# Attention phase: rebalancing the stick-breaking pipeline across ScalarE, VectorE and GpSimd, with triple-buffered stages, a PSUM zero operand for the scan, and output splitting straight from PSUM

A Trainium2 kernel in raw Bass, reviewed for correctness before it was run.

## The reference

~~~python
import jax, jax.numpy as jnp
from jax import lax
import numpy as np
D_MODEL = 1024
BATCH = 1
SEQ = 2048
DEPTH = 1
DEC_BATCH = 1
DEC_SEQ = 32
PAST_LEN = 1024
CHUNK = 64
MIX_WIDTH = D_MODEL
SB_WIDTH = MIX_WIDTH // 2
SB_HEAD_DIM = 64
SB_HEADS = SB_WIDTH // SB_HEAD_DIM
POOL_WIDTH = MIX_WIDTH - SB_WIDTH
POOL_WINDOWS = (2, 4, 8, 16)
POOL_GROUPS = len(POOL_WINDOWS)
POOL_GC = POOL_WIDTH // POOL_GROUPS
POOL_HIST = max(POOL_WINDOWS) - 1
IN_WIDTH = 3 * SB_WIDTH + POOL_WIDTH
D_FF = -(-8 * D_MODEL // (3 * 256)) * 256
Q_BLOCK = 128
ALPHA = (2 * DEPTH) ** 0.25
BETA = (8 * DEPTH) ** -0.25
LN_EPS = 1e-5
kernel_name = "stickbreak_pool_hybrid_stream_step"
def _layer_norm(x, g, b):
    xf = x.astype(jnp.float32)
    mu = jnp.mean(xf, axis=-1, keepdims=True)
    var = jnp.mean(jnp.square(xf - mu), axis=-1, keepdims=True)
    return ((xf - mu) * lax.rsqrt(var + LN_EPS) * g.astype(jnp.float32) + b.astype(jnp.float32)).astype(x.dtype)
def _sb_block(qb, qpos, k, v, kpos):
    z = jnp.einsum('bqhd,bkhd->bhqk', qb.astype(jnp.float32), k.astype(jnp.float32)) * (SB_HEAD_DIM ** -0.5)
    mask = kpos[None, :] < qpos[:, None]
    log_beta = jax.nn.log_sigmoid(z)
    log_1m = jnp.where(mask, log_beta - z, 0.0)
    after = lax.cumsum(log_1m, axis=3, reverse=True) - log_1m
    a = jnp.where(mask, jnp.exp(log_beta + after), 0.0)
    return jnp.einsum('bhqk,bkhd->bqhd', a, v.astype(jnp.float32))
def _stick_breaking(q, k, v, q_start):
    B, T, H, dh = q.shape
    qbs = min(Q_BLOCK, T)
    nblk = T // qbs
    qpos = q_start + jnp.arange(T, dtype=jnp.int32)
    kpos = jnp.arange(k.shape[1], dtype=jnp.int32)
    qs = q.reshape(B, nblk, qbs, H, dh).transpose(1, 0, 2, 3, 4)
    ps = qpos.reshape(nblk, qbs)
    out = lax.map(lambda a: _sb_block(a[0], a[1], k, v, kpos), (qs, ps))
    return out.transpose(1, 0, 2, 3, 4).reshape(B, T, H * dh)
def _pool_mix(u, hist, start_pos, pool_w, pool_scale):
    B, T, C = u.shape
    ue = jnp.concatenate([hist.astype(jnp.float32), u.astype(jnp.float32)], axis=1)
    csum = jnp.concatenate([jnp.zeros((B, 1, C), jnp.float32), jnp.cumsum(ue, axis=1)], axis=1)
    pos = start_pos + jnp.arange(T, dtype=jnp.int32)
    P = POOL_HIST
    diffs = []
    for g, w in enumerate(POOL_WINDOWS):
        lo_c, hi_c = g * POOL_GC, (g + 1) * POOL_GC
        hi = csum[:, P + 1:P + 1 + T, lo_c:hi_c]
        lo = csum[:, P + 1 - w:P + 1 - w + T, lo_c:hi_c]
        cnt = jnp.minimum(w, pos + 1).astype(jnp.float32)[None, :, None]
        diffs.append((hi - lo) / cnt - ue[:, P:, lo_c:hi_c])
    d = jnp.stack(diffs, axis=2)
    y = jnp.einsum('btgc,gcd->btgd', d, pool_w.astype(jnp.float32)).reshape(B, T, C)
    y = y * pool_scale.astype(jnp.float32)
    return y.astype(u.dtype), ue[:, -P:].astype(u.dtype)
def _layer(x, k_hist, v_hist, pool_hist, start_pos, w_in, pool_w, pool_scale, w_out,
           ln1_g, ln1_b, w_gate, w_up, w_down, ln2_g, ln2_b):
    B, T, _ = x.shape
    h = x @ w_in
    q = h[..., :SB_WIDTH].reshape(B, T, SB_HEADS, SB_HEAD_DIM)
    k = h[..., SB_WIDTH:2 * SB_WIDTH].reshape(B, T, SB_HEADS, SB_HEAD_DIM)
    v = h[..., 2 * SB_WIDTH:3 * SB_WIDTH].reshape(B, T, SB_HEADS, SB_HEAD_DIM)
    u = h[..., 3 * SB_WIDTH:]
    k_all = jnp.concatenate([k_hist.astype(k.dtype), k], axis=1)
    v_all = jnp.concatenate([v_hist.astype(v.dtype), v], axis=1)
    a_out = _stick_breaking(q, k_all, v_all, start_pos).astype(x.dtype)
    p_out, new_pool = _pool_mix(u, pool_hist, start_pos, pool_w, pool_scale)
    mix = jnp.concatenate([a_out, p_out], axis=-1) @ w_out
    x1 = _layer_norm(ALPHA * x + mix, ln1_g, ln1_b)
    ffn = (jax.nn.silu(x1 @ w_gate) * (x1 @ w_up)) @ w_down
    y = _layer_norm(ALPHA * x1 + ffn, ln2_g, ln2_b)
    return y, k, v, new_pool
def setup_inputs(seed: int = 0) -> dict:
    key = jax.random.key(seed)
    ks = jax.random.split(key, 16)
    f32 = jnp.float32
    nrm = lambda k_, s: jax.random.normal(k_, s, f32)
    col_scale = jnp.concatenate([jnp.ones((2 * SB_WIDTH,), f32), jnp.full((SB_WIDTH,), BETA, f32),
                                 jnp.ones((POOL_WIDTH,), f32)])
    return {
        "x_prompt": nrm(ks[0], (BATCH, SEQ, D_MODEL)),
        "x_sample": nrm(ks[1], (DEC_BATCH, DEC_SEQ, D_MODEL)),
        "cache_k": nrm(ks[2], (DEC_BATCH, PAST_LEN, SB_HEADS, SB_HEAD_DIM)),
        "cache_v": nrm(ks[3], (DEC_BATCH, PAST_LEN, SB_HEADS, SB_HEAD_DIM)) * BETA,
        "state_pool": nrm(ks[4], (DEC_BATCH, POOL_HIST, POOL_WIDTH)),
        "w_in": nrm(ks[5], (D_MODEL, IN_WIDTH)) * (D_MODEL ** -0.5) * col_scale[None, :],
        "pool_w": nrm(ks[6], (POOL_GROUPS, POOL_GC, POOL_GC)) * (POOL_GC ** -0.5),
        "pool_scale": 1.0 + 0.02 * nrm(ks[7], (POOL_WIDTH,)),
        "w_out": nrm(ks[8], (MIX_WIDTH, D_MODEL)) * (MIX_WIDTH ** -0.5) * BETA,
        "ln1_g": 1.0 + 0.02 * nrm(ks[9], (D_MODEL,)),
        "ln1_b": 0.02 * nrm(ks[10], (D_MODEL,)),
        "w_gate": nrm(ks[11], (D_MODEL, D_FF)) * (D_MODEL ** -0.5),
        "w_up": nrm(ks[12], (D_MODEL, D_FF)) * (D_MODEL ** -0.5) * BETA,
        "w_down": nrm(ks[13], (D_FF, D_MODEL)) * (D_FF ** -0.5) * BETA,
        "ln2_g": 1.0 + 0.02 * nrm(ks[14], (D_MODEL,)),
        "ln2_b": 0.02 * nrm(ks[15], (D_MODEL,)),
    }
def reference(x_prompt, x_sample, cache_k, cache_v, state_pool, w_in, pool_w, pool_scale, w_out,
              ln1_g, ln1_b, w_gate, w_up, w_down, ln2_g, ln2_b):
    Bp = x_prompt.shape[0]
    yp = x_prompt
    ys = x_sample
    for _ in range(DEPTH):
        k_hist0 = jnp.zeros((Bp, 0, SB_HEADS, SB_HEAD_DIM), x_prompt.dtype)
        pool_hist0 = jnp.zeros((Bp, POOL_HIST, POOL_WIDTH), x_prompt.dtype)
        yp, k_p, v_p, pool_p = _layer(yp, k_hist0, k_hist0, pool_hist0, 0, w_in, pool_w, pool_scale, w_out,
                                      ln1_g, ln1_b, w_gate, w_up, w_down, ln2_g, ln2_b)
        ys, k_s, v_s, pool_s = _layer(ys, cache_k, cache_v, state_pool, cache_k.shape[1], w_in, pool_w,
                                      pool_scale, w_out, ln1_g, ln1_b, w_gate, w_up, w_down, ln2_g, ln2_b)
    return (yp, ys, k_p, v_p, pool_p, k_s, v_s, pool_s)
_drawn_inputs = setup_inputs
def setup_inputs(seed=0):
    import zlib
    import numpy as np
    out = dict(_drawn_inputs(seed))
    spreads = {}
    factors = {'cache_k': 20.968,
     'pool_scale': 22.05,
     'ln1_g': 2.813,
     'ln1_b': 2.873,
     'ln2_g': 8.238,
     'ln2_b': 8.231,
     'cache_v': 4.312}
    for name, (base, spread) in spreads.items():
        noise = np.random.default_rng([zlib.crc32(name.encode()), seed]).standard_normal(out[name].shape)
        drawn = base * np.exp(spread * noise) if base else spread * noise
        out[name] = __import__('jax').numpy.asarray(drawn.astype(out[name].dtype))
    for name, factor in factors.items():
        out[name] = (out[name] * factor).astype(out[name].dtype)
    return out
~~~

## The kernel before

This version passed the check below.

Parts that the change does not touch are left out, as marked.

~~~python
from collections import namedtuple
from contextlib import ExitStack, contextmanager
import concourse.bass as bass
from concourse import mybir
F32 = mybir.dt.float32
F32R = mybir.dt.float32r
ALU = mybir.AluOpType
ACT = mybir.ActivationFunctionType
P = 128
D = 1024
KD = D // P
SEQ = 2048
DEC = 32
TOK = SEQ + DEC
PT = SEQ // P
PAST = 1024
CT = PAST // P
SBW = 512
HEADS = 8
HD = 64
HC = SBW // P
WINDOWS = (2, 4, 8, 16)
HIST = 15
FF = 2816
FC = FF // P
ALPHA = 2.0 ** 0.25
EPS = 1e-5
PRIME = 96
NEG = -(2.0 ** 100)
TB = 416
NB = TOK // TB
Item = namedtuple("Item", "head tile key0 width first last group starts_group ends_group")
ITEMS = [Item(u, q, 512 * c, 512 if c < q // 4 else (q % 4 + 1) * P, c == q // 4, c == 0,
              PT // 4 * u + q // 4, q % 4 == 0 and c == q // 4, q % 4 == 3 and c == 0)
         for u in range(2) for q in range(PT) for c in range(q // 4, -1, -1)]
NI = len(ITEMS) // 2
# ... lines 37 to 40 left out
def build(nc, x_prompt, x_sample, cache_k, cache_v, state_pool, w_in, pool_w, pool_scale, w_out,
# ... lines 42 to 56 left out
    qT_d = nc.dram_tensor("qT_scratch", [2, SBW, TOK], F32R).ap()
    kT_d = nc.dram_tensor("kT_scratch", [2, SBW, TOK], F32R).ap()
    kcT_d = nc.dram_tensor("kcT_scratch", [2, SBW, PAST], F32R).ap()
    mixT_d = nc.dram_tensor("mixT_scratch", [2, D, TOK], F32R).ap()
    x1_d = nc.dram_tensor("x1_scratch", [TOK, D], F32).ap()
    top = ExitStack()
    used = []
    def sem(n):
        used.append(nc.alloc_semaphore(name=n))
        return used[-1]
    @contextmanager
    def phase():
        with ExitStack() as ctx:
# ... lines 70 to 75 left out
            for x in used:
                nc.release_semaphore(x)
            used.clear()
    def sb(ctx, n, shape, dt=F32):
        return ctx.enter_context(nc.sbuf_tensor(n, shape, dt))
    with top:
        passed = nc.alloc_semaphore(name="passed")
        bank = [top.enter_context(nc.psum_tensor(f"bank{i}", [P, 512], F32)) for i in range(8)]
# ... lines 84 to 127 left out
def transpose_inputs(nc, sem, sb, passed, bank, ident, xp, xs, ck, xT, kcT_d):
    NX, NK = 4, 2
    with ExitStack() as mem:
# ... lines 131 to 146 left out
        with nc.Block() as block:
            @block.sync
            def _(sp):
                def load_x(t, u, times, rows):
                    sp.wait_ge(turned, t - NX + 1 + PRIME)
                    sp.sem_inc(passed, 1)
                    if rows == P:
                        sp.dma_start(xin[u][:], xp[bass.ds(t * P, P), :]).then_inc(x_loaded[u], 16)
                    else:
                        sp.dma_start(xin[u][0:DEC, :], xs).then_inc(x_loaded[u], 16)
                def load_k(t, u, times):
                    sp.wait_ge(k_turned, t - NK + 1 + PRIME)
                    sp.sem_inc(passed, 1)
                    sp.dma_start(kin[u][:], ck[bass.ds(t * P, P), :]).then_inc(k_loaded[u], 16)
                tiles(sp, load_x, load_k)
            @block.tensor
# ... lines 163 to 186 left out
            def _(act):
# ... lines 188 to 194 left out
                def hi_k(t, u, times):
                    act.wait_ge(k_turned, t + 1 + PRIME)
                    act.wait_ge(stored[u], 32 * times)
                    act.activation(of_keys(u, 0), bank[4 + u][:], ACT.Copy).then_inc(k_hi, 1)
                tiles(act, hi_x, hi_k)
            @block.vector
# ... lines 201 to 214 left out
            def _(pool):
                with pool.Fori(0, CT // NK) as i:
                    for u in range(NK):
                        pool.wait_ge(k_lo, NK * i + u + 1 + PRIME)
                        pool.sem_inc(passed, 1)
                        for j in range(2):
                            pool.dma_start(r32(kcT_d[j].rearrange("(c p) t -> p c t", p=P)
                                               [:, :, bass.ds((NK * i + u) * P, P)]),
                                           r32(kparts[u][:, j, :, :])).then_inc(stored[u], 16)
                for u in range(NK):
                    pool.wait_ge(stored[u], 32 * CT // NK)
def project(nc, ctx, sem, sb, passed, bank, ident, xT, w_in, sp_in, pool_w, pool_scale,
            qT_d, kT_d, mixT_d, kp_out, vp_out, ks_out, vs_out, pp_out, ps_out):
    PAD = 16
    UW = PAD + SEQ + PAD + DEC
# ... lines 230 to 257 left out
    N_ST = {"q": 2, "k": 4, "v": 2, "u": 4}
    def st_before(kind, c):
        return 16 * (sum(N_ST[k] * 4 for k in "qkvu"[:"qkvu".index(kind)]) + N_ST[kind] * c)
    NBT = 5
    LW = PAD + TB + PAD
# ... lines 263 to 265 left out
    U = 4 * NB
# ... lines 267 to 273 left out
    with nc.Block() as block:
        @block.sync
        def _(sp):
            def load(n):
                sp.wait_ge(w_lo, n + PRIME)
                sp.sem_inc(passed, 1)
                sp.dma_start(wraw[:], wv[:, :, bass.ds(n * P, P)]).then_inc(w_loaded, 16)
            sp.wait_ge(pre_done, 1)
            sp.dma_start(hist_in[1:1 + HIST, :], sp_in).then_inc(pre_loaded, 16)
# ... lines 283 to 287 left out
            def store_parts(n, dst, row):
                sp.wait_ge(parts_lo, n + 1 + PRIME)
                sp.sem_inc(passed, 1)
                for j in range(2):
                    sp.dma_start(r32(dst[j, bass.ds(row, P), :]), r32(parts[:, j, :])).then_inc(stored, 16)
            with sp.Fori(0, 2) as i:
                for u in range(2):
                    load(2 * i + u + 2)
                    store_parts(2 * i + u, qT_d, (2 * i + u) * P)
            with sp.Fori(0, 2) as i:
                for u in range(2):
# ... lines 299 to 303 left out
                    sp.dma_start(kp_out.rearrange("(t p) c -> p t c", p=P)[:, :, bass.ds(c * P, P)],
                                 nat3[:, 0:PT, :]).then_inc(stored, 16)
                    sp.dma_start(ks_out[:, bass.ds(c * P, P)], nat3[0:DEC, PT, :]).then_inc(stored, 16)
            with sp.Fori(0, 2) as i:
                for u in range(2):
# ... lines 309 to 312 left out
                    sp.dma_start(vp_out.rearrange("(t p) c -> p t c", p=P)[:, :, bass.ds(c * P, P)],
                                 nat3[:, 0:PT, :]).then_inc(stored, 16)
                    sp.dma_start(vs_out[:, bass.ds(c * P, P)], nat3[0:DEC, PT, :]).then_inc(stored, 16)
            for c in range(4):
                if c < 2:
                    load(c + 14)
                sp.wait_ge(hist_done, 2 + 2 * (c + 1))
                sp.dma_start(pp_out[:, c * P:(c + 1) * P], tails[P - HIST:P, 0, :]).then_inc(stored, 16)
                sp.dma_start(ps_out[:, c * P:(c + 1) * P], tails[DEC - HIST:DEC, 1, :]).then_inc(stored, 16)
                sp.wait_ge(pooled_lo, NB * (c + 1))
                for j in range(2):
                    sp.dma_start(r32(mixT_d[j, SBW + c * P:SBW + (c + 1) * P, :]), r32(parts[:, j, :]))\
                      .then_inc(stored, 16)
            sp.wait_ge(stored, st_before("u", 4))
            sp.sem_inc(passed, 1)
        @block.scalar
        def _(act):
            for x in (w_hi, col_done):
                act.sem_inc(x, PRIME)
            def split_w(n, u):
                act.wait_ge(w_loaded, 16 * (n + 1))
                act.wait_ge(mm_done, NB * (n - 1) + PRIME)
                act.activation(whi[u][:], wraw[:], ACT.Copy).then_inc(w_hi, 1)
            def columns(n, u, scale):
                for b in range(NB):
                    act.wait_ge(mm_done, NB * n + b + 1 + PRIME)
                    act.activation(col[u][:, b * TB:(b + 1) * TB], bank[(NB * u + b) % 2][:, 0:TB],
                                   ACT.Copy, scale=scale).then_inc(col_done, 1)
            split_w(0, 0)
            with act.Fori(0, 2) as i:
# ... lines 343 to 364 left out
            for j in range(U + 3):
                c, b = divmod(j, NB)
                n = 12 + c
                if j < U:
                    act.wait_ge(mm_done, NB * n + b + 1 + PRIME)
                    if c > 0:
                        act.wait_ge(d_done, NB * (c - 1) + min(b + 2, NB))
                    if c > 0 and b == NB - 1:
                        act.wait_ge(hist_turned, c + 1)
# ... lines 374 to 376 left out
                if 0 <= j - 1 < U:
# ... lines 378 to 380 left out
                    if k >= 2:
                        act.wait_ge(pooled_done, k - 1)
                    act.activation(d_parts[k % 2][0][:, 0:w], d_t[:, 0:w], ACT.Copy).then_inc(d_hi, 1)
                if 0 <= j - 3 < U:
                    k = j - 3
# ... lines 386 to 398 left out
        def _(pe):
# ... lines 400 to 419 left out
            def to_natural(m0, n, u, par):
                for b in range(NBT):
                    last_tile = min(4 * b + 4, 17)
                    pe.wait_ge(col_done, NB * n + min(NB, last_tile * P // TB + 1) + PRIME)
                    pe.wait_ge(nat_done, m0 + b - 1 + PRIME)
                    for t in range(4 * b, last_tile):
# ... lines 426 to 438 left out
            for j in range(U + 2):
# ... lines 440 to 442 left out
                if b == 0 and c > 0:
                    pe.wait_ge(col_done, NB * (12 + c) + PRIME)
                    pe.wait_ge(hist_done, 2 * c)
                    pe.transpose(bank[6][:, 0:P], col[0][:, PAD + SEQ - P:PAD + SEQ], ident[:, :])
                    pe.transpose(bank[6][0:DEC, P:2 * P], col[0][:, S0:S0 + DEC], ident[:, :]).then_inc(hist_turned, 1)
                if j >= 2:
                    k = j - 2
# ... lines 450 to 458 left out
        def _(pool):
            pool.sem_inc(parts_hi, PRIME)
            pool.memset(hist_in, 0.0).then_inc(pre_done, 1)
            def hi_parts(n, u, base_st, c):
                pool.wait_ge(col_done, NB * (n + 1) + PRIME)
                pool.sem_inc(passed, 1)
                pool.wait_ge(stored, base_st)
                pool.sem_inc(passed, 1)
                pool.tensor_copy(parts[:, 0, 0:TOK], col[u][:, 0:TOK]).then_inc(parts_hi, 1)
            with pool.Fori(0, 2) as i:
                for u in range(2):
# ... lines 470 to 475 left out
            for k in range(U):
                c, b = divmod(k, NB)
                pool.wait_ge(pooled_out, k + 1)
                if b == 0:
                    pool.wait_ge(stored, st_before("u", c))
                at = slice(b * TB, (b + 1) * TB)
                pool.tensor_copy(parts[:, 0, at], pooled[k % 2]).then_inc(pooled_hi, 1)
                pool.wait_ge(pooled_hi, k + 1)
                pool.tensor_tensor(parts[:, 1, at], pooled[k % 2], r32(parts[:, 0, at]), ALU.subtract)\
                    .then_inc(pooled_lo, 1)
        @block.vector
        def _(dve):
# ... lines 488 to 494 left out
            def split_w(n, u):
                dve.wait_ge(w_hi, n + 1 + PRIME)
                dve.tensor_tensor(wlo[u][:], wraw[:], r32(whi[u][:]), ALU.subtract).then_inc(w_lo, 1)
            def lo_parts(n, u):
                dve.wait_ge(parts_hi, n + 1 + PRIME)
                dve.tensor_tensor(parts[:, 1, 0:TOK], col[u][:, 0:TOK], r32(parts[:, 0, 0:TOK]),
                                  ALU.subtract).then_inc(parts_lo, 1)
            def natural(m0, par, base_st):
                dve.wait_ge(stored, base_st)
                for b in range(NBT):
                    dve.wait_ge(nat_turned, m0 + b + 1 + PRIME)
# ... lines 506 to 530 left out
            with dve.Fori(0, 2) as i:
                for u in range(2):
                    c = 2 * i + u
                    split_w(c + 9, 1 - u)
                    natural(NBT * (c + 4), NBT * u, 32 * c + st_before("v", 0))
            dve.wait_ge(stored, st_before("u", 0))
            dve.wait_ge(nat_turned, NBT * 8 + PRIME)
            dve.memset(col[0][:, 0:PAD], 0.0)
            for j in range(U + 1):
                c, b = divmod(j, NB)
                n = 12 + c
                if j >= 1:
# ... lines 543 to 545 left out
                    dve.tensor_tensor(d_parts[k % 2][1][:, 0:w], d_t[:, 0:w], r32(d_parts[k % 2][0][:, 0:w]),
                                      ALU.subtract).then_inc(d_lo, 1)
                if j < U:
                    if b == 0:
# ... lines 550 to 569 left out
                if b == 1 and c > 0 or j == U:
                    done = c if j < U else 4
                    dve.wait_ge(hist_turned, done + 1)
                    if done > 1:
                        dve.wait_ge(stored, st_before("u", done - 1))
                    dve.tensor_copy(tails[:, 0, :], bank[6][:, 0:P]).then_inc(hist_done, 1)
                    dve.tensor_copy(tails[0:DEC, 1, :], bank[6][0:DEC, P:2 * P]).then_inc(hist_done, 1)
def attend(nc, ctx, sem, sb, passed, bank, ident, ident_r, mask_r, maskd_r, cv, qT_d, kT_d, kcT_d, vp_out, vs_out,
           mixT_d, w_out, wo):
    N = len(ITEMS)
    G = 2 * PT // 4 + 1
    OB = 3
    assert N % 12 == 0 and G % OB == 0
    KW = PAST + P
    k_st = [[sb(ctx, f"k_st{u}{j}", [P, SEQ], F32R) for j in range(2)] for u in range(2)]
    q_st = [sb(ctx, f"q_st{u}", [P, SEQ], F32R) for u in range(2)]
    v_st = [sb(ctx, f"v_st{u}", [P, PT, HD]) for u in range(2)]
    ks = [sb(ctx, f"ks{j}", [P, 2, KW], F32R) for j in range(2)]
    qs = sb(ctx, "qs", [P, 2, P], F32R)
    vs = sb(ctx, "vs", [P, 2, KW // P, HD])
    beta = [sb(ctx, f"beta{b}", [P, 512]) for b in range(3)]
    rest, a_t, aT = ([sb(ctx, f"{n}{b}", [P, 512]) for b in range(2)] for n in ("rest", "a_t", "aT"))
    left = [sb(ctx, f"left{b}", [P, SEQ + 1]) for b in range(2)] + [sb(ctx, "left_sample", [P, KW + 1])]
    o_t = [sb(ctx, f"o_t{b}", [HD, 512]) for b in range(OB)]
    oparts = [sb(ctx, f"oparts{b}", [HD, 2, 512], F32R) for b in range(OB)]
    wraw = sb(ctx, "wo_raw", [P, D])
    wo_loaded, wo_hi, wo_lo = sem("wo_loaded"), sem("wo_hi"), sem("wo_lo")
    loaded = [sem(f"a_loaded{u}") for u in range(2)]
    sample_loaded, zeroed, strips_filled = sem("a_sample_loaded"), sem("a_zeroed"), sem("a_strips_filled")
    z_done, beta_done, rest_done, left_done, turn_done, aT_done, av_done = (
        sem(f"a_{n}") for n in ("z", "beta", "rest", "left", "turn", "aT", "av"))
    a_done = [sem("a_even"), sem("a_odd")]
    o_done, opart_done = sem("a_o"), sem("a_opart")
    stored = [sem(f"a_stored{b}") for b in range(OB)]
    Z_BANK, T_BANK, O_BANK = 0, 4, 6
    NZ = 4
    AT_BETA, AT_LEFT, AT_A, AT_TURN, AT_OUT, AT_V, AT_O = 1, 2, 3, 4, 5, 6, 7
    STEPS = N + AT_O
    def z_bank(n):
        return bank[Z_BANK + n % NZ][:, 0:ITEMS[n].width]
    def half_count(n, i):
        return N // 2 * i + n // 2 + 1
    def strip(n):
        return left[2 if ITEMS[n].head == 2 else ITEMS[n].tile % 2]
    def group_end(n):
        return 0 <= n < N and ITEMS[n].ends_group
    with nc.Block() as block:
        @block.sync
        def _(sp):
            with sp.Fori(0, HEADS // 2) as i:
                for u in range(2):
                    sp.wait_ge(av_done, N * (i - 1) + NI * (u + 1) + PRIME)
                    sp.sem_inc(passed, 1)
                    row = (2 * i + u) * HD
# ... lines 624 to 632 left out
                sp.wait_ge(zeroed, 4)
                sp.wait_ge(av_done, N * i + PRIME)
                sp.sem_inc(passed, 1)
                for h in range(2):
# ... lines 637 to 646 left out
                    sp.dma_start(vs[:, h, 0:CT, :], cv.rearrange("(t p) c -> p t c", p=P)[:, :, bass.ds(row, HD)])\
                      .then_inc(sample_loaded, 16)
                    sp.dma_start(vs[0:DEC, h, CT, :], vs_out[:, bass.ds(row, HD)]).then_inc(sample_loaded, 16)
        @block.tensor
        def _(pe):
            for x in (z_done, turn_done, av_done):
                pe.sem_inc(x, PRIME)
            with pe.Fori(0, HEADS // 2) as i:
                def scores(n):
# ... lines 656 to 658 left out
                    if it.head == 2 and it.first:
                        pe.wait_ge(sample_loaded, 16 * 24 * (i + 1))
                    pe.wait_ge(rest_done, N * i + n - NZ + 1 + PRIME)
                    keys = slice(it.key0, it.key0 + it.width)
                    if it.head < 2:
                        queries = q_st[it.head][:, it.tile * P:(it.tile + 1) * P]
                        terms = [(queries, k_st[it.head][j][:, keys]) for j in range(2)]
                    else:
                        terms = [(qs[:, h, :], ks[j][:, h, keys]) for h in range(2) for j in range(2)]
                    for k, (queries, right) in enumerate(terms):
                        if it.first and k == len(terms) - 1:
                            pe.matmul(z[:, it.width - P:it.width], ident_r[:], (mask_r if it.head < 2 else maskd_r)[:],
                                      start=False, stop=False, skip_group_check=True)
                        m = pe.matmul(z, queries, right, start=k == 0, stop=k == len(terms) - 1)
                    m.then_inc(z_done, 1)
                def turn(n):
                    pe.wait_ge(a_done[n % 2], half_count(n, i) + PRIME)
                    pe.wait_ge(aT_done, N * i + n - 1 + PRIME)
                    for b in range(ITEMS[n].width // P):
                        m = pe.transpose(bank[T_BANK + n % 2][:, b * P:(b + 1) * P],
                                         a_t[n % 2][:, b * P:(b + 1) * P], ident[:, :])
                    m.then_inc(turn_done, 1)
                def values(n):
                    it = ITEMS[n]
                    pe.wait_ge(aT_done, N * i + n + 1 + PRIME)
                    g = it.group
                    if it.starts_group:
                        pe.wait_ge(o_done, G * i + (g if g in (0, G - 1) else g - 1) + PRIME)
                    for b in range(it.width // P):
                        start, stop = it.first and b == 0, it.last and b == it.width // P - 1
                        t = it.key0 // P + b
                        if it.head < 2:
                            m = pe.matmul(bank[O_BANK + g % 2][0:HD, (it.tile % 4) * P:(it.tile % 4 + 1) * P],
                                          v_st[it.head][:, t, :], aT[n % 2][:, b * P:(b + 1) * P],
                                          start=start, stop=stop)
                        else:
                            for h in range(2):
                                m = pe.matmul(bank[O_BANK + h][0:HD, 0:DEC], vs[:, h, t, :],
                                              aT[n % 2][:, b * P + h * DEC:b * P + (h + 1) * DEC],
                                              start=start, stop=stop)
                    m.then_inc(av_done, 1)
                for s in range(STEPS):
                    if 0 <= s - AT_V < N:
                        values(s - AT_V)
                    if 0 <= s - AT_TURN < N:
                        turn(s - AT_TURN)
                    if s < N:
                        scores(s)
        @block.scalar
        def _(act):
            for x in (beta_done, rest_done, o_done):
                act.sem_inc(x, PRIME)
            with act.Fori(0, HEADS // 2) as i:
                for s in range(STEPS + 1):
                    n = s - AT_BETA
                    if 0 <= n < N:
                        w = ITEMS[n].width
                        act.wait_ge(z_done, N * i + n + 1 + PRIME)
                        act.wait_ge(a_done[(n - 3) % 2], half_count(n - 3, i) + PRIME)
                        act.activation(beta[n % 3][:, 0:w], z_bank(n), ACT.Sigmoid).then_inc(beta_done, 1)
                        act.wait_ge(left_done, N * i + n - 1 + PRIME)
                        act.activation(rest[n % 2][:, 0:w], z_bank(n), ACT.Sigmoid, scale=-1.0).then_inc(rest_done, 1)
                    n = s - AT_O
                    if group_end(n):
                        g = ITEMS[n].group
                        act.wait_ge(av_done, N * i + n + 1 + PRIME)
                        act.wait_ge(opart_done, 2 * (G * i + g - OB + 1) + PRIME)
                        if g < G - 1:
                            m = act.activation(o_t[g % OB][:], bank[O_BANK + g % 2][0:HD, :], ACT.Copy)
                        else:
                            for h in range(2):
                                m = act.activation(o_t[g % OB][:, h * DEC:(h + 1) * DEC],
                                                   bank[O_BANK + h][0:HD, 0:DEC], ACT.Copy)
                        m.then_inc(o_done, 1)
        @block.vector
        def _(dve):
            for x in (left_done, aT_done, a_done[1]):
                dve.sem_inc(x, PRIME)
            dve.memset(r32(qs[:]), 0.0).then_inc(zeroed, 1)
            dve.memset(vs[:, :, CT, :], 0.0).then_inc(zeroed, 1)
            for j in range(2):
                dve.memset(r32(ks[j][:, :, PAST:KW]), 0.0).then_inc(zeroed, 1)
            for x in left:
                dve.memset(x[:], 1.0).then_inc(strips_filled, 1)
            dve.wait_ge(strips_filled, len(left))
            with dve.Fori(0, HEADS // 2) as i:
                for s in range(STEPS):
                    n = s - AT_LEFT
                    if 0 <= n < N:
                        w, at = ITEMS[n].width, ITEMS[n].key0
                        dve.wait_ge(rest_done, N * i + n + 1 + PRIME)
                        if ITEMS[n].first:
                            for m in (n - 2, n - 3):
                                dve.wait_ge(a_done[m % 2], half_count(m, i) + PRIME)
                        else:
                            dve.wait_ge(left_done, N * i + n + PRIME)
                        back = rest[n % 2][:, 0:w][:, ::-1]
                        dve.tensor_tensor_scan(strip(n)[:, at:at + w][:, ::-1], back, back,
                                               1.0 if ITEMS[n].first else strip(n)[:, at + w:at + w + 1],
                                               ALU.mult, ALU.min).then_inc(left_done, 1)
                    n = s - AT_A
                    if 0 <= n < N and n % 2 == 1:
                        w, at = ITEMS[n].width, ITEMS[n].key0
                        dve.wait_ge(left_done, N * i + n + 1 + PRIME)
                        dve.wait_ge(turn_done, N * i + n - 1 + PRIME)
                        dve.tensor_tensor(a_t[1][:, 0:w], beta[n % 3][:, 0:w], strip(n)[:, at + 1:at + w + 1],
                                          ALU.mult).then_inc(a_done[1], 1)
                    n = s - AT_OUT
                    if 0 <= n < N:
                        w = ITEMS[n].width
                        dve.wait_ge(turn_done, N * i + n + 1 + PRIME)
                        dve.wait_ge(av_done, N * i + n - 1 + PRIME)
                        dve.tensor_copy(aT[n % 2][:, 0:w], bank[T_BANK + n % 2][:, 0:w]).then_inc(aT_done, 1)
        @block.gpsimd
        def _(pool):
            for x in (a_done[0], opart_done, wo_hi, wo_lo):
                pool.sem_inc(x, PRIME)
            with pool.Fori(0, HEADS // 2) as i:
                def outputs(g, stage):
                    w = 512 if g < G - 1 else 2 * DEC
                    out, parts = o_t[g % OB], oparts[g % OB]
                    if stage == 0:
                        pool.wait_ge(o_done, G * i + g + 1 + PRIME)
                        pool.sem_inc(passed, 1)
                        pool.wait_ge(stored[g % OB], 32 * (G // OB * i + g // OB))
                        pool.sem_inc(passed, 1)
                        pool.tensor_copy(parts[:, 0, 0:w], out[:, 0:w]).then_inc(opart_done, 1)
                    elif stage == 1:
                        pool.wait_ge(opart_done, 2 * (G * i + g) + 1 + PRIME)
                        pool.sem_inc(passed, 1)
                        pool.tensor_tensor(parts[:, 1, 0:w], out[:, 0:w], r32(parts[:, 0, 0:w]), ALU.subtract)\
                            .then_inc(opart_done, 1)
                    else:
                        pool.wait_ge(opart_done, 2 * (G * i + g) + 2 + PRIME)
                        pool.sem_inc(passed, 1)
                        if g < G - 1:
                            for j in range(2):
                                pool.dma_start(r32(mixT_d[j, bass.ds((2 * i + g // 4) * HD, HD),
                                                          (g % 4) * 512:(g % 4 + 1) * 512]),
                                               r32(parts[:, j, :])).then_inc(stored[g % OB], 16)
                        else:
                            for j in range(2):
                                pool.dma_start(r32(mixT_d[j, bass.ds(2 * i * HD, 2 * HD), SEQ:TOK]
                                                   .rearrange("(h d) t -> d h t", h=2)),
                                               r32(parts[:, j, 0:w].rearrange("d (h t) -> d h t", h=2)))\
                                    .then_inc(stored[g % OB], 16)
                def split_w_out(k, stage):
                    c = 2 * i + k
                    if stage == 0:
                        pool.wait_ge(wo_lo, c + PRIME)
                        pool.sem_inc(passed, 1)
                        pool.dma_start(wraw[:], w_out[bass.ds(c * P, P), :]).then_inc(wo_loaded, 16)
                    elif stage == 1:
                        pool.wait_ge(wo_loaded, 16 * c + 16)
                        pool.sem_inc(passed, 1)
                        pool.tensor_copy(wo[0][:, bass.ds(c, 1), :].rearrange("p a n -> p (a n)"), wraw[:])\
                            .then_inc(wo_hi, 1)
                    else:
                        pool.wait_ge(wo_hi, c + 1 + PRIME)
                        pool.sem_inc(passed, 1)
                        pool.tensor_tensor(wo[1][:, bass.ds(c, 1), :].rearrange("p a n -> p (a n)"), wraw[:],
                                           r32(wo[0][:, bass.ds(c, 1), :]).rearrange("p a n -> p (a n)"), ALU.subtract)\
                            .then_inc(wo_lo, 1)
                W_OUT_STEPS = {20: (0, 0), 28: (0, 1), 32: (0, 2), 50: (1, 0), 60: (1, 1), 64: (1, 2)}
                for s in range(STEPS + 6):
                    n = s - AT_A
                    if 0 <= n < N and n % 2 == 0:
                        w, at = ITEMS[n].width, ITEMS[n].key0
                        pool.wait_ge(left_done, N * i + n + 1 + PRIME)
                        pool.sem_inc(passed, 1)
                        pool.wait_ge(turn_done, N * i + n - 1 + PRIME)
                        pool.sem_inc(passed, 1)
                        pool.tensor_tensor(a_t[0][:, 0:w], beta[n % 3][:, 0:w], strip(n)[:, at + 1:at + w + 1],
                                           ALU.mult).then_inc(a_done[0], 1)
                    for stage in range(3):
                        n = s - AT_O - 1 - stage
                        if group_end(n):
                            outputs(ITEMS[n].group, stage)
                    if s in W_OUT_STEPS:
                        split_w_out(*W_OUT_STEPS[s])
            for b in range(OB):
                pool.wait_ge(stored[b], 32 * G // OB * HEADS // 2)
def mix_norm(nc, ctx, sem, sb, passed, bank, eps_t, xp, xs, mixT_d, wo, ln_g, ln_b, x1_d):
    NX = 4
    xin = [sb(ctx, f"m_x{u}", [P, D]) for u in range(NX)]
    mixT = [sb(ctx, f"m_mixT{u}", [P, 2, KD, P], F32R) for u in range(2)]
    gain, bias = sb(ctx, "m_gain", [P, D]), sb(ctx, "m_bias", [P, D])
    stats = [sb(ctx, f"m_stats{u}", [P, 2, 6]) for u in range(2)]
    mv = [sb(ctx, f"m_mv{u}", [P, 2]) for u in range(2)]
    lnv = [sb(ctx, f"m_lnv{u}", [P, 1]) for u in range(2)]
# ... lines 849 to 855 left out
    LAST = PT
# ... lines 857 to 866 left out
    with nc.Block() as block:
        @block.sync
        def _(sp):
            sp.dma_start(gain[:], ln_g.rearrange("(a n) -> a n", a=1).broadcast_to([P, D])).then_inc(par_loaded, 16)
            sp.dma_start(bias[:], ln_b.rearrange("(a n) -> a n", a=1).broadcast_to([P, D])).then_inc(par_loaded, 16)
            def load(i, o):
# ... lines 873 to 875 left out
                for j in range(2):
                    sp.dma_start(r32(mixT[o % 2][:, j, :, 0:rows]),
                                 r32(mixT_d[j].rearrange("(k p) t -> p k t", p=P)[:, :, bass.ds(t * P, rows)]))\
                      .then_inc(mixT_loaded[o % 2], 16)
                sp.wait_ge(stored[o % NX], 16 * (i + o // NX))
                sp.sem_inc(passed, 1)
                src = xs if o == LAST else xp[bass.ds(t * P, P), :]
                sp.dma_start(xin[o % NX][0:rows, :], src).then_inc(x_loaded[o % NX], 16)
            slots(sp, load, 0)
            for u in range(NX):
                sp.wait_ge(stored[u], 16 * (PT // NX + (u == LAST % NX)))
        @block.tensor
        def _(pe):
# ... lines 889 to 902 left out
        def _(act):
# ... lines 904 to 906 left out
            def deviation(i, o):
# ... lines 908 to 911 left out
                act.wait_ge(normed, t - 1 + PRIME)
                act.activation(rstd[u][:], lnv[u][:], ACT.Exp, scale=-0.5).then_inc(rs, 1)
            slots(act, deviation, 0)
        @block.vector
# ... lines 916 to 944 left out
        def _(pool):
# ... lines 946 to 948 left out
            def affine(i, o):
                t, x, rows = NX * i + o, xin[o % NX], rows_of(o)
                pool.wait_ge(normed, t + 1 + PRIME)
                pool.sem_inc(passed, 1)
                pool.tensor_tensor(x[:], x[:], gain[:], ALU.mult).then_inc(scaled, 1)
                pool.wait_ge(scaled, t + 1 + PRIME)
                pool.sem_inc(passed, 1)
                pool.tensor_tensor(x[:], x[:], bias[:], ALU.add).then_inc(shifted, 1)
                pool.wait_ge(shifted, t + 1 + PRIME)
                pool.sem_inc(passed, 1)
                pool.dma_start(x1_d[bass.ds(t * P, rows), :], x[0:rows, :]).then_inc(stored[o % NX], 16)
            slots(pool, affine, 0)
def ffn(nc, ctx, sem, sb, passed, bank, ident, eps_t, x1_d, w_gate, w_up, w_down, ln_g, ln_b, yp, ys):
    NT, TW = 3, 352
    TPB = 3
    TILES = (8, 9)
    XB = 9
    WIDTH = (8 * P, 8 * P + DEC)
# ... lines 967 to 1000 left out
    LOOP = FC // 2 - 1
    BEHIND = 3
    with nc.Block() as block:
        @block.sync
        def _(sp):
# ... lines 1006 to 1011 left out
            def load_down(blk, f):
                sp.wait_ge(d_lo[blk], f + PRIME)
                sp.sem_inc(passed, 1)
                sp.dma_start(draw[:], w_down[bass.ds(f * P, P), :]).then_inc(d_loaded[blk], 16)
            def load_x(blk, t):
                rows = rows_of(blk, t)
# ... lines 1018 to 1051 left out
        def _(pe):
            def turn(blk, n):
                for t in tiles_of(blk, n):
                    rows = rows_of(blk, t)
# ... lines 1056 to 1072 left out
            def downs(blk, f, u, n):
                ND = 2 * TILES[blk]
# ... lines 1075 to 1111 left out
        def _(act):
            for x in (*x_hi, *x_scaled, *g_hi, *d_hi, *sig, *h_hi, *lnd, *rs, *normed):
                act.sem_inc(x, PRIME)
            def split_gate(blk, f, u):
                act.wait_ge(g_loaded[blk], 32 * f + 32)
                act.wait_ge(gate_up[blk], NT * (f - 1) + PRIME)
                act.activation(gw[u][0][0][:], graw[0][:], ACT.Copy)
                act.activation(gw[u][1][0][:], graw[1][:], ACT.Copy).then_inc(g_hi[blk], 1)
            def split_down(blk, f, u):
                act.wait_ge(d_loaded[blk], 16 * f + 16)
                act.wait_ge(down[blk], 2 * TILES[blk] * (f - 1) + PRIME)
                act.activation(dw[u][0][:], draw[:], ACT.Copy).then_inc(d_hi[blk], 1)
            def sigmoid(blk, f, u, n):
                b, at = (NT * u + n) % 2, cols(blk, n)
                w = at.stop - at.start
                act.wait_ge(gate_up[blk], NT * f + n + 1 + PRIME)
                act.wait_ge(silu[blk], NT * f + n - 1 + PRIME)
                act.activation(e_t[b][:, 0:w], bank[2 * b][:, 0:w], ACT.Sigmoid).then_inc(sig[blk], 1)
            def hidden(blk, f, u, n):
                b, at = (NT * u + n) % 2, cols(blk, n)
                act.wait_ge(prod[blk], NT * f + n + 1 + PRIME)
                act.wait_ge(down[blk], 2 * TILES[blk] * (f - 1) + PRIME)
                act.activation(hT[u][0][:, at], h_t[b][:, 0:at.stop - at.start], ACT.Copy).then_inc(h_hi[blk], 1)
            def chunk(blk, f, u, more=True):
                for n in range(NT):
# ... lines 1137 to 1142 left out
            def deviation(blk, t):
                act.wait_ge(var[blk], t + 1 + PRIME)
                act.activation(lnv[t % 2][:], mv[t % 2][:, 1:2], ACT.Ln, bias=eps_t[:]).then_inc(lnd[blk], 1)
                act.wait_ge(lnd[blk], t + 1 + PRIME)
                act.activation(rstd[t % 2][:], lnv[t % 2][:], ACT.Exp, scale=-0.5).then_inc(rs[blk], 1)
                act.wait_ge(rs[blk], t + 1 + PRIME)
                act.wait_ge(scaled[blk], t + 1 + PRIME)
# ... lines 1150 to 1152 left out
            def hi_of_x(blk, t):
# ... lines 1154 to 1157 left out
                x = acc[0:rows_of(blk, t), t, :]
                act.activation(x, x, ACT.Copy, scale=ALPHA).then_inc(x_scaled[blk], 1)
            for blk in range(2):
                if blk:
# ... lines 1162 to 1183 left out
        def _(dve):
# ... lines 1185 to 1194 left out
            def split_down(blk, f, u):
                dve.wait_ge(d_hi[blk], f + 1 + PRIME)
                dve.tensor_tensor(dw[u][1][:], draw[:], r32(dw[u][0][:]), ALU.subtract).then_inc(d_lo[blk], 1)
            def hidden(blk, f, u, n):
                b, at = (NT * u + n) % 2, cols(blk, n)
# ... lines 1200 to 1205 left out
                dve.wait_ge(h_lo[blk], NT * f + n - 1 + PRIME)
                dve.tensor_tensor(h, bank[2 * b][:, 0:w], e, ALU.mult).then_inc(silu[blk], 1)
                dve.wait_ge(silu[blk], NT * f + n + 1 + PRIME)
                dve.tensor_tensor(h, bank[2 * b + 1][:, 0:w], h, ALU.mult).then_inc(prod[blk], 1)
                dve.wait_ge(h_hi[blk], NT * f + n + 1 + PRIME)
                dve.tensor_tensor(hT[u][1][:, at], h, r32(hT[u][0][:, at]), ALU.subtract).then_inc(h_lo[blk], 1)
            def sums(blk, f, u, n):
                for t in tiles_of(blk, n):
                    sum_of_tile(blk, f, u, t)
            def sum_of_tile(blk, f, u, t):
                ND = 2 * TILES[blk]
# ... lines 1217 to 1286 left out
_INS = ["x_prompt", "x_sample", "cache_k", "cache_v", "state_pool", "w_in", "pool_w", "pool_scale", "w_out",
        "ln1_g", "ln1_b", "w_gate", "w_up", "w_down", "ln2_g", "ln2_b"]
_OUTS = [(1, SEQ, D), (1, DEC, D), (1, SEQ, HEADS, HD), (1, SEQ, HEADS, HD), (1, HIST, SBW),
         (1, DEC, HEADS, HD), (1, DEC, HEADS, HD), (1, HIST, SBW)]
def kernel(**inputs):
# ... lines 1292 to 1297 left out
    for name in _INS:
        a = _np.ascontiguousarray(inputs[name])
        arrays[f"in_{name}_dram"] = a
        args.append(nc.dram_tensor(f"in_{name}_dram", a.shape, _mybir.dt.from_np(a.dtype), kind="ExternalInput").ap())
    for i, shape in enumerate(_OUTS):
        args.append(nc.dram_tensor(f"out_{i}_dram", shape, _mybir.dt.float32, kind="ExternalOutput").ap())
# ... lines 1304 to 1307 left out
~~~

## The change

The change redistributes the elementwise work of the attention pipeline. GpSimd now forms every attention tile, ScalarE and VectorE share the evacuation of the transposes by parity, and the output is split into high and low parts directly from PSUM instead of through an SBUF copy. `rest` and `a_t` gain a third buffer. The score banks drop from four to three, so that a zeroed PSUM bank can be the scan's second operand and the scan needs only one SBUF tensor stream.

~~~diff
--- before.py
+++ after.py
@@ -586,24 +586,23 @@
     v_st = [sb(ctx, f"v_st{u}", [P, PT, HD]) for u in range(2)]
     ks = [sb(ctx, f"ks{j}", [P, 2, KW], F32R) for j in range(2)]
     qs = sb(ctx, "qs", [P, 2, P], F32R)
     vs = sb(ctx, "vs", [P, 2, KW // P, HD])
-    beta = [sb(ctx, f"beta{b}", [P, 512]) for b in range(3)]
-    rest, a_t, aT = ([sb(ctx, f"{n}{b}", [P, 512]) for b in range(2)] for n in ("rest", "a_t", "aT"))
+    beta, rest, a_t = ([sb(ctx, f"{n}{b}", [P, 512]) for b in range(3)] for n in ("beta", "rest", "a_t"))
+    aT = [sb(ctx, f"aT{b}", [P, 512]) for b in range(2)]
     left = [sb(ctx, f"left{b}", [P, SEQ + 1]) for b in range(2)] + [sb(ctx, "left_sample", [P, KW + 1])]
-    o_t = [sb(ctx, f"o_t{b}", [HD, 512]) for b in range(OB)]
     oparts = [sb(ctx, f"oparts{b}", [HD, 2, 512], F32R) for b in range(OB)]
     wraw = sb(ctx, "wo_raw", [P, D])
     wo_loaded, wo_hi, wo_lo = sem("wo_loaded"), sem("wo_hi"), sem("wo_lo")
     loaded = [sem(f"a_loaded{u}") for u in range(2)]
     sample_loaded, zeroed, strips_filled = sem("a_sample_loaded"), sem("a_zeroed"), sem("a_strips_filled")
-    z_done, beta_done, rest_done, left_done, turn_done, aT_done, av_done = (
-        sem(f"a_{n}") for n in ("z", "beta", "rest", "left", "turn", "aT", "av"))
-    a_done = [sem("a_even"), sem("a_odd")]
-    o_done, opart_done = sem("a_o"), sem("a_opart")
+    z_done, rest_done, left_done, a_done, turn_done, av_done = (
+        sem(f"a_{n}") for n in ("z", "rest", "left", "a", "turn", "av"))
+    aT_done = [sem("a_aT_even"), sem("a_aT_odd")]
+    o_hi, o_lo = sem("a_o_hi"), sem("a_o_lo")
     stored = [sem(f"a_stored{b}") for b in range(OB)]
-    Z_BANK, T_BANK, O_BANK = 0, 4, 6
-    NZ = 4
+    Z_BANK, ZERO_BANK, T_BANK, O_BANK = 0, 3, 4, 6
+    NZ = 3
     AT_BETA, AT_LEFT, AT_A, AT_TURN, AT_OUT, AT_V, AT_O = 1, 2, 3, 4, 5, 6, 7
     STEPS = N + AT_O
     def z_bank(n):
         return bank[Z_BANK + n % NZ][:, 0:ITEMS[n].width]
@@ -671,20 +670,20 @@
                                       start=False, stop=False, skip_group_check=True)
                         m = pe.matmul(z, queries, right, start=k == 0, stop=k == len(terms) - 1)
                     m.then_inc(z_done, 1)
                 def turn(n):
-                    pe.wait_ge(a_done[n % 2], half_count(n, i) + PRIME)
-                    pe.wait_ge(aT_done, N * i + n - 1 + PRIME)
+                    pe.wait_ge(a_done, N * i + n + 1 + PRIME)
+                    pe.wait_ge(aT_done[n % 2], half_count(n - 2, i) + PRIME)
                     for b in range(ITEMS[n].width // P):
                         m = pe.transpose(bank[T_BANK + n % 2][:, b * P:(b + 1) * P],
-                                         a_t[n % 2][:, b * P:(b + 1) * P], ident[:, :])
+                                         a_t[n % 3][:, b * P:(b + 1) * P], ident[:, :])
                     m.then_inc(turn_done, 1)
                 def values(n):
                     it = ITEMS[n]
-                    pe.wait_ge(aT_done, N * i + n + 1 + PRIME)
+                    pe.wait_ge(aT_done[n % 2], half_count(n, i) + PRIME)
                     g = it.group
                     if it.starts_group:
-                        pe.wait_ge(o_done, G * i + (g if g in (0, G - 1) else g - 1) + PRIME)
+                        pe.wait_ge(o_lo, G * i + (g if g in (0, G - 1) else g - 1) + PRIME)
                     for b in range(it.width // P):
                         start, stop = it.first and b == 0, it.last and b == it.width // P - 1
                         t = it.key0 // P + b
                         if it.head < 2:
@@ -703,106 +702,99 @@
                     if 0 <= s - AT_TURN < N:
                         turn(s - AT_TURN)
                     if s < N:
                         scores(s)
+        def out_views(g):
+            if g < G - 1:
+                return [(bank[O_BANK + g % 2][0:HD, :], slice(0, 512))]
+            return [(bank[O_BANK + h][0:HD, 0:DEC], slice(h * DEC, (h + 1) * DEC)) for h in range(2)]
         @block.scalar
         def _(act):
-            for x in (beta_done, rest_done, o_done):
+            for x in (rest_done, aT_done[1], o_hi):
                 act.sem_inc(x, PRIME)
             with act.Fori(0, HEADS // 2) as i:
                 for s in range(STEPS + 1):
                     n = s - AT_BETA
                     if 0 <= n < N:
                         w = ITEMS[n].width
                         act.wait_ge(z_done, N * i + n + 1 + PRIME)
-                        act.wait_ge(a_done[(n - 3) % 2], half_count(n - 3, i) + PRIME)
-                        act.activation(beta[n % 3][:, 0:w], z_bank(n), ACT.Sigmoid).then_inc(beta_done, 1)
-                        act.wait_ge(left_done, N * i + n - 1 + PRIME)
-                        act.activation(rest[n % 2][:, 0:w], z_bank(n), ACT.Sigmoid, scale=-1.0).then_inc(rest_done, 1)
+                        act.wait_ge(a_done, N * i + n - 2 + PRIME)
+                        act.activation(beta[n % 3][:, 0:w], z_bank(n), ACT.Sigmoid)
+                        act.wait_ge(left_done, N * i + n - 2 + PRIME)
+                        act.activation(rest[n % 3][:, 0:w], z_bank(n), ACT.Sigmoid, scale=-1.0).then_inc(rest_done, 1)
+                    n = s - AT_OUT
+                    if 0 <= n < N and n % 2 == 1:
+                        w = ITEMS[n].width
+                        act.wait_ge(turn_done, N * i + n + 1 + PRIME)
+                        act.wait_ge(av_done, N * i + n - 1 + PRIME)
+                        act.activation(aT[1][:, 0:w], bank[T_BANK + 1][:, 0:w], ACT.Copy).then_inc(aT_done[1], 1)
                     n = s - AT_O
                     if group_end(n):
                         g = ITEMS[n].group
                         act.wait_ge(av_done, N * i + n + 1 + PRIME)
-                        act.wait_ge(opart_done, 2 * (G * i + g - OB + 1) + PRIME)
-                        if g < G - 1:
-                            m = act.activation(o_t[g % OB][:], bank[O_BANK + g % 2][0:HD, :], ACT.Copy)
-                        else:
-                            for h in range(2):
-                                m = act.activation(o_t[g % OB][:, h * DEC:(h + 1) * DEC],
-                                                   bank[O_BANK + h][0:HD, 0:DEC], ACT.Copy)
-                        m.then_inc(o_done, 1)
+                        act.wait_ge(stored[g % OB], 32 * (G // OB * i + g // OB))
+                        for src, at in out_views(g):
+                            m = act.activation(oparts[g % OB][:, 0, at], src, ACT.Copy)
+                        m.then_inc(o_hi, 1)
         @block.vector
         def _(dve):
-            for x in (left_done, aT_done, a_done[1]):
+            for x in (left_done, aT_done[0], o_lo):
                 dve.sem_inc(x, PRIME)
             dve.memset(r32(qs[:]), 0.0).then_inc(zeroed, 1)
             dve.memset(vs[:, :, CT, :], 0.0).then_inc(zeroed, 1)
             for j in range(2):
                 dve.memset(r32(ks[j][:, :, PAST:KW]), 0.0).then_inc(zeroed, 1)
             for x in left:
                 dve.memset(x[:], 1.0).then_inc(strips_filled, 1)
-            dve.wait_ge(strips_filled, len(left))
+            dve.memset(bank[ZERO_BANK][:], 0.0).then_inc(strips_filled, 1)
+            dve.wait_ge(strips_filled, len(left) + 1)
             with dve.Fori(0, HEADS // 2) as i:
-                for s in range(STEPS):
+                for s in range(STEPS + 1):
                     n = s - AT_LEFT
                     if 0 <= n < N:
                         w, at = ITEMS[n].width, ITEMS[n].key0
                         dve.wait_ge(rest_done, N * i + n + 1 + PRIME)
                         if ITEMS[n].first:
-                            for m in (n - 2, n - 3):
-                                dve.wait_ge(a_done[m % 2], half_count(m, i) + PRIME)
+                            dve.wait_ge(a_done, N * i + n - 1 + PRIME)
                         else:
                             dve.wait_ge(left_done, N * i + n + PRIME)
-                        back = rest[n % 2][:, 0:w][:, ::-1]
-                        dve.tensor_tensor_scan(strip(n)[:, at:at + w][:, ::-1], back, back,
+                        dve.tensor_tensor_scan(strip(n)[:, at:at + w][:, ::-1], rest[n % 3][:, 0:w][:, ::-1],
+                                               bank[ZERO_BANK][:, 0:w],
                                                1.0 if ITEMS[n].first else strip(n)[:, at + w:at + w + 1],
-                                               ALU.mult, ALU.min).then_inc(left_done, 1)
-                    n = s - AT_A
-                    if 0 <= n < N and n % 2 == 1:
-                        w, at = ITEMS[n].width, ITEMS[n].key0
-                        dve.wait_ge(left_done, N * i + n + 1 + PRIME)
-                        dve.wait_ge(turn_done, N * i + n - 1 + PRIME)
-                        dve.tensor_tensor(a_t[1][:, 0:w], beta[n % 3][:, 0:w], strip(n)[:, at + 1:at + w + 1],
-                                          ALU.mult).then_inc(a_done[1], 1)
+                                               ALU.mult, ALU.max).then_inc(left_done, 1)
                     n = s - AT_OUT
-                    if 0 <= n < N:
+                    if 0 <= n < N and n % 2 == 0:
                         w = ITEMS[n].width
                         dve.wait_ge(turn_done, N * i + n + 1 + PRIME)
                         dve.wait_ge(av_done, N * i + n - 1 + PRIME)
-                        dve.tensor_copy(aT[n % 2][:, 0:w], bank[T_BANK + n % 2][:, 0:w]).then_inc(aT_done, 1)
+                        dve.tensor_copy(aT[0][:, 0:w], bank[T_BANK][:, 0:w]).then_inc(aT_done[0], 1)
+                    n = s - AT_O
+                    if group_end(n):
+                        g = ITEMS[n].group
+                        dve.wait_ge(o_hi, G * i + g + 1 + PRIME)
+                        for src, at in out_views(g):
+                            m = dve.tensor_tensor(oparts[g % OB][:, 1, at], src, r32(oparts[g % OB][:, 0, at]),
+                                                  ALU.subtract)
+                        m.then_inc(o_lo, 1)
         @block.gpsimd
         def _(pool):
-            for x in (a_done[0], opart_done, wo_hi, wo_lo):
+            for x in (a_done, wo_hi, wo_lo):
                 pool.sem_inc(x, PRIME)
             with pool.Fori(0, HEADS // 2) as i:
-                def outputs(g, stage):
-                    w = 512 if g < G - 1 else 2 * DEC
-                    out, parts = o_t[g % OB], oparts[g % OB]
-                    if stage == 0:
-                        pool.wait_ge(o_done, G * i + g + 1 + PRIME)
-                        pool.sem_inc(passed, 1)
-                        pool.wait_ge(stored[g % OB], 32 * (G // OB * i + g // OB))
-                        pool.sem_inc(passed, 1)
-                        pool.tensor_copy(parts[:, 0, 0:w], out[:, 0:w]).then_inc(opart_done, 1)
-                    elif stage == 1:
-                        pool.wait_ge(opart_done, 2 * (G * i + g) + 1 + PRIME)
-                        pool.sem_inc(passed, 1)
-                        pool.tensor_tensor(parts[:, 1, 0:w], out[:, 0:w], r32(parts[:, 0, 0:w]), ALU.subtract)\
-                            .then_inc(opart_done, 1)
-                    else:
-                        pool.wait_ge(opart_done, 2 * (G * i + g) + 2 + PRIME)
-                        pool.sem_inc(passed, 1)
+                def store_outputs(g):
+                    parts, w = oparts[g % OB], 512 if g < G - 1 else 2 * DEC
+                    pool.wait_ge(o_lo, G * i + g + 1 + PRIME)
+                    pool.sem_inc(passed, 1)
+                    for j in range(2):
                         if g < G - 1:
-                            for j in range(2):
-                                pool.dma_start(r32(mixT_d[j, bass.ds((2 * i + g // 4) * HD, HD),
-                                                          (g % 4) * 512:(g % 4 + 1) * 512]),
-                                               r32(parts[:, j, :])).then_inc(stored[g % OB], 16)
+                            pool.dma_start(r32(mixT_d[j, bass.ds((2 * i + g // 4) * HD, HD),
+                                                      (g % 4) * 512:(g % 4 + 1) * 512]),
+                                           r32(parts[:, j, :])).then_inc(stored[g % OB], 16)
                         else:
-                            for j in range(2):
-                                pool.dma_start(r32(mixT_d[j, bass.ds(2 * i * HD, 2 * HD), SEQ:TOK]
-                                                   .rearrange("(h d) t -> d h t", h=2)),
-                                               r32(parts[:, j, 0:w].rearrange("d (h t) -> d h t", h=2)))\
-                                    .then_inc(stored[g % OB], 16)
+                            pool.dma_start(r32(mixT_d[j, bass.ds(2 * i * HD, 2 * HD), SEQ:TOK]
+                                               .rearrange("(h d) t -> d h t", h=2)),
+                                           r32(parts[:, j, 0:w].rearrange("d (h t) -> d h t", h=2)))\
+                                .then_inc(stored[g % OB], 16)
                 def split_w_out(k, stage):
                     c = 2 * i + k
                     if stage == 0:
                         pool.wait_ge(wo_lo, c + PRIME)
@@ -821,20 +813,19 @@
                             .then_inc(wo_lo, 1)
                 W_OUT_STEPS = {20: (0, 0), 28: (0, 1), 32: (0, 2), 50: (1, 0), 60: (1, 1), 64: (1, 2)}
                 for s in range(STEPS + 6):
                     n = s - AT_A
-                    if 0 <= n < N and n % 2 == 0:
+                    if 0 <= n < N:
                         w, at = ITEMS[n].width, ITEMS[n].key0
                         pool.wait_ge(left_done, N * i + n + 1 + PRIME)
                         pool.sem_inc(passed, 1)
-                        pool.wait_ge(turn_done, N * i + n - 1 + PRIME)
+                        pool.wait_ge(turn_done, N * i + n - 2 + PRIME)
                         pool.sem_inc(passed, 1)
-                        pool.tensor_tensor(a_t[0][:, 0:w], beta[n % 3][:, 0:w], strip(n)[:, at + 1:at + w + 1],
-                                           ALU.mult).then_inc(a_done[0], 1)
-                    for stage in range(3):
-                        n = s - AT_O - 1 - stage
-                        if group_end(n):
-                            outputs(ITEMS[n].group, stage)
+                        pool.tensor_tensor(a_t[n % 3][:, 0:w], beta[n % 3][:, 0:w], strip(n)[:, at + 1:at + w + 1],
+                                           ALU.mult).then_inc(a_done, 1)
+                    n = s - AT_O - 2
+                    if group_end(n):
+                        store_outputs(ITEMS[n].group)
                     if s in W_OUT_STEPS:
                         split_w_out(*W_OUT_STEPS[s])
             for b in range(OB):
                 pool.wait_ge(stored[b], 32 * G // OB * HEADS // 2)
~~~

## The check

The check is the build for the chip, then a run in the instruction-level simulator with its race detector on. The run must end, and the outputs must be finite and agree with the reference within bounds. The ways it can end:

A. it passes
B. a data race: two accesses to the same memory (SBUF, PSUM or DRAM) that nothing orders, a PSUM bank conflict among them
C. a semaphore race: a wait that different increments can meet, or an increment or clear that is not ordered with a wait and can change what the wait sees
D. deadlock or hang: instructions wait on each other for ever, whether the build finds the cycle, the simulator stops, or the run times out
E. NaN or inf turns up in an output or on the way
F. wrong values: finite, but they differ from the reference by more than the check allows
G. a read of memory that was never written or still holds another tile's data, or an access out of bounds
H. the build refuses the kernel: no space, an operand or instruction that the hardware rules do not allow, or a check of the builder such as low-precision accumulation
I. the chip stops the program with an error

## The review, before the run

N is a multiple of 12: 80 prompt items plus the sample items, taken as 84 below. G is 9 and OB is 3. The ring indices `n % 3`, `n % 2` and `n % NZ` therefore carry over cleanly between trips of `Fori`.

**Score banks, now three.** `scores(n)` waits for `rest_done` at `N * i + n - NZ + 1 + PRIME`, which means rest(n-3) is done. The beta activation no longer increments anything, but it precedes the rest activation on ScalarE. The old `beta_done` had no waiter in the code shown. The passing kernel already relies on a later increment covering an earlier instruction (`gw[u][0][0]`, then `g_hi`).

**beta, rest, a_t (three slots each).**
- beta(n) waits for `a_done` at n-2, so a(n-3), its last reader, is done.
- rest(n) waits for `left_done` at n-2, so scan n-3 is done.
- a(n) waits for `turn_done` at n-2, so transpose n-3 is done.
- beta reaches GpSimd through rest_done, then left_done.

**Strips.** The first item of a tile waits for `a_done, N * i + n - 1 + PRIME`, so a(n-2) is done. Tile q-1 has at least one item, so every reader of tile q-2 is at n-2 or earlier. Later items write `[at, at+w)`, while a(n-1) reads from `at+w+1` upward. The scan still waits for its predecessor before reading its initial column.

**Transpose banks and aT.** `half_count(n - 2, i)` gives 42i for n = 0 and n = 1, and counts only items of that parity afterwards. Even items are incremented only by VectorE, odd ones only by ScalarE, and each owner primes its own semaphore. Both copies wait for `av_done` at n-1, so values(n-2) has released `aT`. Bank 4 is read only by VectorE and bank 5 only by ScalarE.

**Output banks.** ScalarE reads after `av_done`. VectorE reads the same bank only after `o_hi`, so the two reads cannot collide. PE restarts the bank after `o_lo`, which covers both readers. The sample group uses banks 6 and 7 and waits for all eight earlier groups. Groups 0 and 1 of the next trip wait for the whole previous trip.

**oparts.** ScalarE waits for `stored[g % OB]` at `32 * (G // OB * i + g // OB)`. Each group adds two DMAs of 16, with three groups per slot per trip. The next store to a slot cannot be issued before this wait, so no other increment can meet it. VectorE's write of the low half inherits the order through `o_hi`. The final wait is 384 = 32·3·4.

**Zero bank.** Bank 3 leaves the score ring when NZ becomes 3. All 512 columns are zeroed, and `strips_filled` reaches 4 = `len(left) + 1` before the loop. Only VectorE touches it here. The scan has one PSUM tensor input, which the Trainium skill's PSUM page allows (at most one per VectorE instruction).

**Deadlock.** The tightest place is the sample group's start. For the preceding group end e, values(e+1) is in PE step e+7 and needs `o_lo` in VectorE step e+7, which needs `o_hi` in ScalarE step e+7.
- ScalarE step e+7 needs av(e) and z(e+6), both PE step e+6.
- It also needs a(e+3) from GpSimd step e+6 and left(e+3) from VectorE step e+5.
- Within a step the order ScalarE, VectorE, PE is acyclic.
- The remaining waits all point to earlier steps.
- VectorE's last `o_lo` is at s = N+6 and GpSimd's last store at s = N+8, both inside their loops.

**Numerics.** `max(rest*state, 0)` equals `rest*state`, because both factors are nonnegative. The old `min` gave the same value. The high part is still rounded to F32R, and the low part still subtracts that rounded view from the fp32 sum. The fp32 Copy for odd `aT` adds no rounding.

**Space and names.** SBUF loses 6 KiB of `o_t` and gains 4 KiB per partition. No removed semaphore or buffer name remains in the shown code.

**Least trusted.** The handoff PE → ScalarE → VectorE → PE on the output banks, particularly the two-instruction sample case where only the last instruction increments. In-order completion on each engine closes it.

Chances: A 0.88, B 0.03, C 0.015, D 0.02, E 0.01, F 0.015, G 0.005, H 0.02, I 0.005.

Forecast: A

## The result

The version passed the check. It also gave the right result on a Trainium2 chip.

## Why

The version passed the simulator check with its race detector on and gave the right result on a Trainium2 chip. No variant with a part left out was run, so each statement below of what another choice would have done is a reading of the code, not a run.

**Output banks.** Two engines now read each output bank. ScalarE copies the high part after `act.wait_ge(av_done, N * i + n + 1 + PRIME)`. VectorE subtracts only after `dve.wait_ge(o_hi, G * i + g + 1 + PRIME)`, so it finds the high part written and never reads the bank beside ScalarE. PE starts a group after a wait on `o_lo`, which follows both reads. Had VectorE waited on `av_done` instead, it could have read `oparts` too early, and the two reads could have met in one bank and quadrant. The Trainium skill's PSUM page counts even a read beside a read there as a collision.

**`oparts`.** ScalarE overwrites a slot after `act.wait_ge(stored[g % OB], 32 * (G // OB * i + g // OB))`. Each slot serves three groups per trip, with two DMAs of 16 each. The slot's next stores need `o_lo` of group g, which needs `o_hi`, which follows this wait, so no newer increment can meet it. GpSimd waits only for `o_lo`. That also orders its read of the high half, through `o_hi`.

**Three slots for `beta`, `rest` and `a_t`.** The distance in each wait matches three slots:
- beta(n) waits for a(n-3).
- rest(n) waits for scan n-3.
- a(n) waits for transpose n-3, through `pool.wait_ge(turn_done, N * i + n - 2 + PRIME)`.

The assert `N % 12 == 0` makes N a multiple of 3, so the ring continues across trips. Keeping two slots with the looser wait would have let rest(n) overwrite rest(n-2) before its scan.

**The zero bank.** `NZ = 3` takes bank 3 out of the score ring. `dve.wait_ge(strips_filled, len(left) + 1)` covers the added memset, four increments in all. With `NZ` left at 4, scores would have overwritten the zeros. The values hold because `max(rest * state, 0)` is `rest * state` for nonnegative factors, and `min(rest * state, rest)` was the same while the state was at most 1. The scan has one PSUM tensor input.

**Transposes by parity.** Each element of `aT_done` is primed and incremented by one engine only. `half_count(n - 2, i)` gives N/2 · i for n = 0 and n = 1, so the first two turns of a trip wait for all earlier copies of their parity. The last reader of `aT` is covered by the wait on `av_done`.

**Deadlock.** The tight place is the sample group's start. Let e be the last item of the group before it. In PE code, values(e) and turn(e+2) stand in step e+6, and values(e+1), which waits for `o_lo`, stands first in step e+7. ScalarE's copy for e is in its step e+7 and needs values(e). With N at 84, e is 79: no beta or rest is left in that step, and the odd `aT` copy ahead of it, for e+2, needs turn(e+2) and values(e). All of that precedes PE's waiting point. VectorE's subtraction then needs only that copy and earlier steps, so the chain ends.

**Not settled.** The sample items and several loads are in lines left out. Instructions without an increment, such as the beta activation, rely on ScalarE completing in order. The runs agree with that but do not test it separately. Nothing shown gives a time.

## On a chip

A simulator pass leaves open whether an instruction that carries no increment of its own has always landed when a later one on the same engine signals, and whether PSUM accesses stay apart at the chip's real timing. The Trainium skill's VectorE page reports stale same-engine reads on silicon where no semaphore stands between. Here the chip result was right, which speaks for the runs made but not for every timing.

## The review in hindsight

The forecast was right. The deciding step was the output banks: "VectorE reads the same bank only after `o_hi`, so the two reads cannot collide", together with the start wait on `o_lo` and the step-by-step order "ScalarE, VectorE, PE is acyclic". That closed the race and the deadlock at the one place where three engines hand over a bank.

Three small gaps remain. At the sample group's start, with N taken as 84, e is 79, so z(e+6) does not exist; what stands ahead of the output copy is the odd `aT` copy for e+2, which the review does not list. The turn(e+2) and values(e) it needs are in PE step e+6, so the conclusion holds. "The remaining waits all point to earlier steps" was asserted without numbers for the new ScalarE wait on `stored`. The store of group g-3 sits at GpSimd step e'+9, where e' is that group's last item. Within a trip, groups 0 to 7 have 4, 8, 12, 16, 4, 8, 12 and 16 items by the `ITEMS` expression, so e' is well over nine items back. Across trips GpSimd's earlier trip never waits on the later one.

"In-order completion on each engine closes it" names a property that no quoted line shows. The skill's PSUM page gives strict FIFO queues, which does not by itself say that the earlier write has landed; the runs agree with it but do not prove it.

## What to carry to other kernels

When a stage gains a buffer, recompute every reuse wait from the new slot count and check that the item count per loop trip is a multiple of it. When a second engine starts to read a PSUM bank, put a wait between the two reads and let the writer wait on the later one. When work moves between engines, check that each semaphore is primed and incremented by the engine that now does the work, and walk the steps of all engines once around the new handoff.
